# A change to a kernel

A Trainium2 kernel in raw Bass. Each change is traced through the code before it is run; then its result is given, and at the end why.

## The inputs

From the reference program:

~~~python
D_MODEL = 1024
BATCH = 1
SEQ = 512
DEPTH = 1
D_MIX = D_MODEL
DN_WIDTH = D_MIX // 2
DN_HEAD_K = 128
DN_HEAD_V = 128
DN_HEADS = DN_WIDTH // DN_HEAD_V
CONV_WIDTH = 4
CHUNK = 64
DF_WIDTH = D_MIX - DN_WIDTH
DF_HEAD_QK = 64
DF_HEAD_V = 2 * DF_HEAD_QK
DF_HEADS = DF_WIDTH // DF_HEAD_V
Q_BLOCK = 128
EPS = 1e-6
DN_QK = DN_HEADS * DN_HEAD_K
DN_V = DN_HEADS * DN_HEAD_V
DF_QK = DF_HEADS * 2 * DF_HEAD_QK
DF_V = DF_HEADS * DF_HEAD_V
COL_SIZES = (DN_QK, DN_QK, DN_V, DN_V, DN_HEADS, DN_HEADS, DF_QK, DF_QK, DF_V, DF_V)
IN_COLS = sum(COL_SIZES)
COL_OFFSETS = tuple(int(o) for o in np.cumsum(COL_SIZES)[:-1])
N_META = 16
D_FF = 2816
RET_HEADS = 4
RET_DK = 256
RET_DV = 512
RET_CHUNK = 128
ATT_HEADS = 8
ATT_DH = 128
IDX_HEADS = 8
IDX_DH = 64
TOPK_MAX = 256
DSA_QBLOCK = 32
ROPE_THETA = 10000.0
RET_QK = RET_HEADS * RET_DK
RET_V = RET_HEADS * RET_DV
ATT_W = ATT_HEADS * ATT_DH
IDX_Q = IDX_HEADS * IDX_DH
D_IN = sum(IN_SPLITS)
_drawn_inputs = setup_inputs
def setup_inputs(seed=0):
    out = dict(first_inputs(seed))
    for name, value in second_inputs(seed + 1).items():
        if name != "x":
            out[name + "_2"] = value
    return out
def setup_inputs(seed=0):
    import zlib
    import numpy as np
    out = dict(_drawn_inputs(seed))
    spreads = {}
    factors = {'q_gain': 2.765,
     'k_gain': 3.041,
     'lambda_q1': 8.0,
     'lambda_k1': 8.0,
     'lambda_k2': 21.64,
     'df_out_gain': 2.93,
     'ffn1_norm_2': 5.893,
     'mix_norm_2': 4.23,
     'ffn2_norm_2': 7.811,
     'final_norm_2': 8.269,
     'lambda_q2': 3.98}
    for name, (base, spread) in spreads.items():
        noise = np.random.default_rng([zlib.crc32(name.encode()), seed]).standard_normal(out[name].shape)
        drawn = base * np.exp(spread * noise) if base else spread * noise
        out[name] = __import__('jax').numpy.asarray(drawn.astype(out[name].dtype))
    for name, factor in factors.items():
        out[name] = (out[name] * factor).astype(out[name].dtype)
    return out
~~~

## The kernel

This version passes the check below. Parts that the changes do not touch are left out, as marked.

~~~python
from contextlib import ExitStack
import numpy as np
import concourse.bass as bass
from concourse import mybir
F32 = mybir.dt.float32
F32R = mybir.dt.float32r
ALU = mybir.AluOpType
ACT = mybir.ActivationFunctionType
AX = mybir.AxisListType
P = 128
D = 1024
KD = D // P
T = 512
M = 16
# ... lines 15 to 17 left out
NQ = T // P
# ... lines 19 to 26 left out
CH = 64
# ... lines 28 to 40 left out
def results():
    r = []
    add = lambda key, blocks=0: r.append((key, blocks))
# ... lines 44 to 48 left out
            add(("hn", i))
    add(("ab",), 1)
    add(("ab_t",))
# ... lines 52 to 80 stand in the diff
        aside()
        for c in range(2):
# ... lines 83 to 89 stand in the diff
    assert point == POINTS * NQ
    while point < LAST_POINT:
        aside()
# ... lines 93 to 124 left out
    for hd in range(RET_H):
# ... lines 126 to 133 left out
        for kt in range(NQ + 1):
# ... lines 135 to 163 left out
def norms_after(j):
    return (2 * (j - 9), 2 * (j - 9) + 1) if j >= 9 else ()
POINTS = 18
# ... lines 167 to 174 stand in the diff
def dense_points():
    units, points = aside_units(), []
    for count, first, last in STRETCHES:
        share = [SHARE[p % POINTS] for p in range(first, last + 1)]
# ... lines 179 to 220 left out
PAIR_STEPS = 2 * NQ
# ... lines 222 to 227 left out
def att_head(s):
    pair, j, _ = att_step(s)
# ... lines 230 to 236 left out
    for key, _ in projection_keys(g):
# ... lines 238 to 245 left out
def done_beside(s):
    units, keys = beside(s), dict(projection_keys(0))
    last = {u[0]: u for u in projection_units(0)}
    return [(u[0], keys[u[0]]) for u in units if u == last[u[0]]]
def fill_places():
    units, complete = {}, {}
    for g in range(ATT_H // 2):
        todo = projection_units(g + 1)
        cost, places, before = sum(u[3] for u in todo), 2 * PAIR_STEPS, 0
        for u in todo:
            at = 2 * PAIR_STEPS * g + before * places // cost
# ... lines 257 to 262 left out
def filled(at):
    return [(key, dict(projection_keys(key[1] if key[0] != "ga" else ATT_H // 2))[key]) for key in FILLED.get(at, [])]
RESULTS = results()
ROTATED = [k for k, _ in RESULTS if k[0] in ("ik", "iq", "aq", "ak")]
PLACE = {}
# ... lines 268 to 274 stand in the diff
    elif _key in ASIDE_DENSE:
        _p = {("dv", 1): (2, 2), ("dqk", 4): (0, 1), ("dz", 1): (0, 1), ("dz", 3): (0, 1), ("dqk", 5): (2, 1)}.get(_key, (4, 1))
    elif _key in [("ho", i) for i in LATE_HEADS]:
        _p = (6 + LATE_HEADS.index(_key[1]), 1)
    elif _key[0] == "wo":
        _p = ([4, 0, 1, 2, 5, 6, 7, 3][_key[1]], 1)
    elif _key[0] in ("qkv", "ab", "ab_t"):
# ... lines 282 to 288 left out
    elif _key[0] in ("aq", "ak", "av", "AS", "AP", "AV") or _key[0] == "ga" and _key[1] >= 4:
# ... lines 290 to 295 left out
    elif _key[0] in ("PT", "PV"):
# ... lines 297 to 308 left out
for _key, _n in RESULTS:
# ... lines 310 to 313 left out
    elif _key[0] in ("dv", "rv"):
        READY[_key] = ("used", _b + 4)
    elif _key[0] in ("hn", "ho"):
# ... lines 317 to 324 left out
def constants():
    i = np.arange(P)
    s, c = i[:, None], i[None, :]
    same = (s // CH) == (c // CH)
    parts = {
        "ident": s == c,
        "ones": s == s + 0 * c,
# ... lines 332 to 343 stand in the diff
    out, at = [], 0
    for name, m in parts.items():
        CONST[name] = (at, at + m.shape[1])
        at += m.shape[1]
        out.append(np.broadcast_to(m, (P, m.shape[1])).astype(np.float32))
# ... lines 349 to 366 left out
    for hd in range(RET_H):
# ... lines 368 to 378 left out
class Own:
    def __init__(self, engine, sem):
        self.engine, self.sem, self.count, self.last = engine, sem, 0, None
    def own(self, ins):
        self.count += 1
        ins.then_inc(self.sem, 1)
        self.last = (self.sem, self.count)
    def sig(self, ins, sem, value):
        ins.then_inc(sem, 1)
        self.last = (sem, value)
    def sync(self):
        self.engine.wait_ge(*self.last)
def build(nc, w_dram, x_dram, meta_dram, const_dram, small_dram, rot_dram, dec_dram, out_dram):
    with ExitStack() as ctx:
        def sb(name, shape, dt=F32, scope=ctx):
            return scope.enter_context(nc.sbuf_tensor(name, shape, dt))
# ... lines 395 to 420 left out
        with ExitStack() as scope:
            fb = lambda name, shape, dt=F32, scope=scope: sb(name, shape, dt, scope)
            qkv = fb("qkv", [P, 12, T])
            dsz = fb("dsz", [P, 4, T])
            dqk = fb("dqk", [P, 8, T])
            dv = fb("dv", [P, NQ, T])
# ... lines 427 to 433 stand in the diff
            Pm = [Sx[i][0] for i in range(2)]
            PTs = fb("prob_t", [P, T])
            sz = qkv[:, 4:12, 0:2 * P].rearrange("p (a j) t -> p a j t", a=2)
            mx = [fb(f"mx{i}", [P, 2]) for i in range(2)]
            sums_ = [fb(f"sum{i}", [P, 2]) for i in range(2)]
            ab = fb("ab", [P, NQ, 8])
            tA = fb("tA", [P, NQ, 4])
            tB = fb("tB", [P, NQ, 4])
# ... lines 442 to 450 stand in the diff
            f_hi = sb("f_hi", [P, KF, TT], F32R, scope)
            f_lo = sb("f_lo", [P, KF, TT], F32R, scope)
        with ExitStack() as mix:
# ... lines 454 to 502 left out
        s_res = sem("result_ready")
        s_evac = {p: sem(f"evac_bank{p[0]}_{p[1]}") for p in sorted({(a, b) for a, b, _ in PLACE.values()})}
# ... lines 505 to 520 left out
        s_dn = sem("delta_vector")
        s_da = sem("delta_scalar")
# ... lines 523 to 554 left out
        def K(name):
            a, b = CONST[name]
            return const[:, a:b] if b <= N_KEPT else const1[:, a - N_KEPT:b - N_KEPT]
# ... lines 558 to 560 left out
        def wait_result(eng, key):
            kind, value = READY[key]
            eng.wait_ge({"used": s_used, "summed": s_sqd, "result": s_res}[kind], value)
        def evac_at(key):
            bank, n, count = PLACE[key]
            return s_evac[bank, n], count
        def wait_evac(eng, key):
            eng.wait_ge(*evac_at(key))
# ... lines 569 to 580 stand in the diff
            for j in range(RING):
                if j:
# ... lines 583 to 592 left out
        def _(act):
            A = Own(act, s_a)
            made = {"w": 0, "sq": 0, "rs": 0, "x": 0, "table": None}
            def w_split(upto):
                while made["w"] < min(upto + 1, BLOCKS_PADDED):
# ... lines 598 to 601 left out
                    nc.scalar.activation(w_hi[b % RING][:], w_raw[b % RING][:], ACT.Copy).then_inc(s_hi, 1)
# ... lines 603 to 613 left out
            def squares_chunk(n):
                q = made["sq"]
                act.wait_ge(s_sqd, q - KD - 1)
                nc.scalar.activation(heads(square[q % 2][:, 0:T]), qkv[:, 0:4, n * P:n * P + P], ACT.Square).then_inc(s_sq, 1)
# ... lines 618 to 646 left out
            def ffn(i, c0):
# ... lines 648 to 652 left out
                def w_next(b, g, per):
# ... lines 654 to 656 left out
                    nc.scalar.activation(w_hi[b % RING][:], w_raw[b % RING][:], ACT.Copy).then_inc(s_hi, 1)
                made["table"] = None
                def pair(g, first):
                    for j in range(2):
# ... lines 661 to 667 left out
                        nc.scalar.activation(f_hi[:, g * 2 + (first + j), c0:TT], xt[j][:, c0:TT], ACT.Copy).then_inc(s_xhi, 1)
# ... lines 669 to 675 left out
                if i == 1:
                    for j in range(KD + 1):
                        if j < KD:
                            w_split(b1 + 3 * j + RING - 1)
                        if j:
                            wait_evac(act, ("down", i, j - 1))
                            nc.scalar.activation(x_hi[:, j - 1, :], h[:, j - 1, :], ACT.Copy, scale=sml("mix_gain", j - 1)).then_inc(s_uhi, 1)
# ... lines 683 to 698 left out
            for k in range(KD):
                if k % 2 == 0:
                    act.wait_ge(s_x[k // 2], 16)
                nc.scalar.activation(mixed_hi[:, k, :], h[:, k, TQ], ACT.Copy, scale=sml("norm_gain", k)).then_inc(s_uhi, 1)
# ... lines 703 to 742 left out
            A.sig(nc.scalar.activation(lamt[:, 2:4], slot(("lam",))[:, 0:2], ACT.Exp), *evac_at(("lam",)))
            da = [1]
# ... lines 745 to 751 stand in the diff
                chains(p)
                for key in ASIDE_DENSE:
                    if dense_done(key) == p:
                        name, j = key
                        if name == "dv":
                            for i in range(2):
                                wait_result(act, ("dv", i))
                                A.sig(nc.scalar.activation(dv[:, 2 * i:2 * i + 2, :].rearrange("p a c -> p (a c)"),
                                                           slot(("dv", i))[:, :], ACT.Copy), *evac_at(("dv", i)))
                            continue
                        wait_result(act, key)
                        src, dst = slot(key)[:, 0:T], (dsz if name == "dz" else dqk)[:, j % 8, :]
                        if name == "z":
                            src, dst = src.rearrange("p (a t) -> p a t", a=2), sz[:, :, j, :]
                        A.sig(nc.scalar.activation(dst, src, ACT.Copy), *evac_at(key))
                w_split(BLOCK[ASIDE_DENSE[0]] + aside_blocks(p + 1) + RING - 1)
            def chains(p):
# ... lines 769 to 800 left out
                if e is not None:
                    w = (e % NQ + 1) * P
                    key = ("PT", e // NQ, e % NQ)
                    if e:
                        wait_result(act, ("PV", (e - 1) // NQ, (e - 1) % NQ))
# ... lines 806 to 833 stand in the diff
            squares_chunk(3)
            wait_evac(act, ("PV", DF_H - 1, NQ - 1))
# ... lines 836 to 858 left out
            def rotate(key, half, w, heads=None):
# ... lines 860 to 865 left out
                for p in heads or range(0, P, 2 * half):
                    for a, b in ((p, p + half), (p + half, p)):
                        if w == T:
                            ins = nc.scalar.activation(square[i % 2][a:a + half, 0:T], slot(key)[b:b + half, 0:T], ACT.Copy)
                        else:
                            ins = nc.scalar.activation(halves(square[i % 2][:])[a:a + half], ps_all(key)[b:b + half], ACT.Copy)
# ... lines 872 to 876 left out
            for j in range(4):
# ... lines 878 to 880 left out
                if j == 0:
                    wait_evac(act, ("ik",))
                    nc.scalar.activation(ik[0:64, :], ik[64:128, :], ACT.Copy).then_inc(s_ik, 1)
            def pack(at):
                for c, part in ((0, x2_hi), (16, x2_hi), (32, x2_lo)):
                    nc.scalar.activation(xm[:, :, c:c + 16], part[:, :, at:at + 16], ACT.Copy).then_inc(s_xm, 1)
# ... lines 887 to 1024 left out
        def _(dve):
# ... lines 1026 to 1061 left out
            for k in range(KD):
# ... lines 1063 to 1065 left out
                nc.vector.scalar_tensor_tensor(mixed_lo[:, k, :], h[:, k, TQ], sml("norm_gain", k), mixed_hi[:, k, :].bitcast(F32),
                                               ALU.mult, ALU.subtract).then_inc(s_ulo, 1)
            for k in range(1, KD):
# ... lines 1069 to 1071 left out
                ins = nc.vector.tensor_tensor(squares0[0], squares0[0], squares0[k], ALU.add)
# ... lines 1073 to 1101 left out
            for j in range(12):
# ... lines 1103 to 1113 left out
                for i in (1, 2, 3):
                    V.sync()
                    ins = nc.vector.scalar_tensor_tensor(qkv[:, j, i:T], ps[:, 0:T - i], cw(3 - i), qkv[:, j, i:T],
# ... lines 1117 to 1138 left out
            V.own(nc.vector.tensor_tensor(tA[:], tA[:], g[:], ALU.max))
            V.sync()
            V.sig(nc.vector.tensor_scalar(tB[:], g[:], 0.0, None, ALU.max), s_g, 1)
            for i in norms_after(12):
                head_norm(i)
            dve.wait_ge(s_da, 1)
            V.own(nc.vector.tensor_tensor(tB[:], tB[:], tA[:], ALU.add))
# ... lines 1146 to 1154 stand in the diff
                V.sig(ins, s_dn, dn[0])
            def per_token(ap):
# ... lines 1157 to 1163 stand in the diff
                V.sig(nc.vector.scalar_tensor_tensor(dst, dqk[:, i - 4, :], sml("df_gain"), rs[r % 2][:, 0:T], ALU.mult, ALU.mult),
                      s_rsd, r + 1)
                made["rs"] += 1
# ... lines 1167 to 1172 left out
            def aside():
                p = point[0]
                point[0] += 1
                for i in norm_at(p, 3):
                    head_norm(8 + i)
                for i, first in HO_POINT.items():
                    if p == first + 3 and i < 4:
                        chunk_scaled(i)
                    elif p == first + 3:
                        head_scaled(i, dqk[:, i - 4, :])
                if p < DF_START or (p - DF_START) % 2 == 0:
                    return
                e = df_at(p, 1)
                if e is not None:
                    j, n, i = e // NQ, e % NQ, e % 2
                    w = (n + 1) * P
                    dve.wait_ge(s_dfa, 2 * e + 2)
                    V.own(nc.vector.reciprocal(sums_[i][:], sums_[i][:]))
                    V.sync()
                    V.own(nc.vector.tensor_scalar(sums_[i][:, 1:2], sums_[i][:, 1:2], lamt[:, 5:6], None, ALU.mult))
                    V.sync()
                    V.own(nc.vector.tensor_scalar(Sx[i][1][:, 0:w], Sx[i][1][:, 0:w], sums_[i][:, 1:2], None, ALU.mult))
                    V.sync()
                    V.sig(nc.vector.scalar_tensor_tensor(Pm[i][:, 0:w], Sx[i][0][:, 0:w], sums_[i][:, 0:1], Sx[i][1][:, 0:w],
                                                         ALU.mult, ALU.add), s_dfp, e + 1)
                s = df_at(p, 0)
                if s is not None:
                    j, n, i = s // NQ, s % NQ, s % 2
                    w = (n + 1) * P
                    key = ("S", j, n)
                    if s >= 2:
                        wait_result(dve, ("PT", (s - 2) // NQ, (s - 2) % NQ))
                    wait_result(dve, key)
                    for c in range(2):
                        ins = nc.vector.tensor_tensor_reduce(Sx[i][c][:, 0:w], slot(key)[:, c * 512:c * 512 + w],
                                                             K("causal")[:, T - w:T], 1.0, NEG, ALU.add, ALU.max, mx[i][:, c:c + 1])
                        V.own(ins) if c == 0 else V.sig(ins, *evac_at(key))
                    V.sync()
                    V.sig(nc.vector.tensor_scalar(mx[i][:], mx[i][:], -1.0, None, ALU.mult), s_df, 2 + s)
                e = df_at(p, 3)
                if e is not None:
                    j, n = e // NQ, e % NQ
                    key = ("PV", j, n)
# ... lines 1216 to 1284 stand in the diff
                    spread(n + 1)
                aside()
                wait_evac(dve, ("u", n))
# ... lines 1288 to 1309 stand in the diff
            dve.wait_ge(s_silu, 8 + 1)
            def head_out(i):
                def maker(dst, m):
                    src = qkv[:, i, :] if i < 4 else dqk[:, i - 4, :] if i in HO_POINT else dst
# ... lines 1314 to 1354 left out
            def ffn(i, c0):
# ... lines 1356 to 1361 left out
                def pair(g, first):
                    for j in range(2):
# ... lines 1364 to 1378 left out
                        nc.vector.tensor_tensor(f_lo[:, g * 2 + f, c0:TT], xt[j][:, c0:TT],
                                                f_hi[:, g * 2 + f, c0:TT].bitcast(F32), ALU.subtract).then_inc(s_xlo, 1)
# ... lines 1381 to 1406 left out
                for j in range(KD - 1 if i == 2 else KD):
                    down(("down", i, j), j, 0, w)
                    if i == 1:
                        dve.wait_ge(s_uhi, KD + j + 1)
                        nc.vector.scalar_tensor_tensor(x_lo[:, j, :], h[:, j, :], sml("mix_gain", j), x_hi[:, j, :].bitcast(F32),
                                                       ALU.mult, ALU.subtract).then_inc(s_ulo, 1)
# ... lines 1413 to 1493 left out
            for s in range(IX_STEPS):
# ... lines 1495 to 1498 left out
                for a in range(2):
                    V.sync()
                    before = K("causal")[:, T - w:T] if (j, a) == (0, 0) else score[n - 1][:, 0:w]
                    ins = nc.vector.scalar_tensor_tensor(score[n - 1][:, 0:w], relu[s % 2][:, a, 0:w], iw[:, n, 2 * j + a:2 * j + a + 1],
# ... lines 1503 to 1568 left out
            for hd in range(RET_H):
# ... lines 1570 to 1586 left out
                for kt in range(NQ + 1):
# ... lines 1588 to 1591 left out
                    if kt < NQ:
                        ins = nc.vector.tensor_tensor(rst[:, kt, q0:T], slot(key)[:, 0:w], dec[:, d0:d0 + w], ALU.mult)
                    else:
                        ins = nc.vector.tensor_tensor(rstm[0:M, 0:w], slot(key)[0:M, 0:w], dec[0:M, 0:w], ALU.mult)
# ... lines 1596 to 1646 left out
        def _(pe):
            done = {"sq": 0, "acc": 0}
            def begin(key):
                for last in FREE[key]:
                    wait_evac(pe, last)
                return slot(key)
            def mm(out, lhsT, rhs, start, stop):
                return nc.tensor.matmul(out, lhsT, rhs, start=start, stop=stop)
# ... lines 1655 to 1671 left out
            def total(key, n, w):
# ... lines 1673 to 1680 left out
                m.then_inc(s_res, 1)
# ... lines 1682 to 1696 left out
            for j in range(12):
                dense(("qkv", j), [(0, 0, T)], unscaled, made_before=0 if j == 0 else None, made=s_ulo)
                if j == 1:
                    pe.wait_ge(s_const, 16)
                    pe.wait_ge(s_acc, 1)
                    mm(begin(("norm", 0))[:, 0:T], K("ones"), squares0[0], True, True).then_inc(s_res, 1)
# ... lines 1703 to 1705 left out
            def few_t(name, count, src):
# ... lines 1707 to 1710 left out
                m.then_inc(s_res, 1)
# ... lines 1712 to 1718 left out
            ps = begin(("lam",))
            mm(ps[:, 0:2], K("ones")[0:64], lamt[0:64, 0:2], True, True).then_inc(s_res, 1)
            def four(key, f):
                ps = begin(key)
# ... lines 1723 to 1729 stand in the diff
                for key, u in [unit for at, unit in zip(DENSE_POINTS, ASIDE_UNITS) if at == p]:
                    if u == 0:
                        begin(key)
                        if key[0] == "dv":
                            begin(("dv", 0))
# ... lines 1735 to 1757 left out
                if s is not None:
# ... lines 1759 to 1763 left out
                    m.then_inc(s_res, 1)
                e = df_at(p, 2)
                if e is not None:
# ... lines 1767 to 1770 left out
                        m = nc.tensor.transpose(ps[:, kt * P:kt * P + P], Pm[i][:, kt * P:kt * P + P], K("ident"))
                    m.then_inc(s_res, 1)
                e = df_at(p, 3)
                if e is not None:
                    j, n, i = e // NQ, e % NQ, e % 2
                    wait_evac(pe, ("PT", j, n))
                    ps = begin(("PV", j, n))
                    for kt in range(n + 1):
# ... lines 1779 to 1817 stand in the diff
                aside()
                for c in range(2):
                    rr = slice(c * CH, c * CH + CH)
                    i = 2 * n + c
# ... lines 1822 to 1845 stand in the diff
            def out_part(j, first, last):
                key, b = ("wo", j), BLOCK[("wo", j)]
                if first == 0:
                    begin(key)
# ... lines 1850 to 1866 left out
            def ffn(i, parts):
# ... lines 1868 to 1923 left out
                def total_half(a):
# ... lines 1925 to 1927 left out
                    mm(ps[:, 0:256], K("ones"), square[1][:, a * 256:a * 256 + 256], True, True).then_inc(s_res, 1)
                down(KD - 1, 0, ("down", i, "first half"), [(0, M, middle)], False).then_inc(s_res, 1)
# ... lines 1930 to 1962 left out
            def unit(key, n, k, _):
# ... lines 1964 to 1991 left out
                if (n, k) == (NQ - 1, KD - 1):
                    m.then_inc(s_res, 1)
# ... lines 1994 to 1996 left out
            for s in range(IX_STEPS):
# ... lines 1998 to 2003 left out
                m.then_inc(s_res, 1)
# ... lines 2005 to 2010 left out
            for s in range(ATT_STEPS + 2):
                if s < ATT_STEPS:
# ... lines 2013 to 2021 left out
                    m.then_inc(s_res, 1)
                for piece in FILL.get(2 * s, []):
                    unit(*piece)
                if 1 <= s <= ATT_STEPS:
# ... lines 2026 to 2029 left out
                    nc.tensor.transpose(ps[0:M, 0:P], Ax[i][:, 0:M], K("ident"))
                    for kt in range(n + 1):
                        m = nc.tensor.transpose(ps[:, (kt + 1) * P:(kt + 2) * P], Ax[i][:, M + kt * P:M + kt * P + P], K("ident"))
                    m.then_inc(s_res, 1)
                for piece in FILL.get(2 * s + 1, []):
                    unit(*piece)
                if s >= 2:
# ... lines 2037 to 2046 left out
                    m.then_inc(s_res, 1)
# ... lines 2048 to 2050 left out
            for hd in range(RET_H):
# ... lines 2052 to 2058 left out
                for kt in range(NQ + 1):
# ... lines 2060 to 2065 left out
                    m.then_inc(s_res, 1)
# ... lines 2067 to 2070 left out
                for d in range(4):
# ... lines 2072 to 2076 left out
                    m.then_inc(s_res, 1)
# ... lines 2078 to 2082 left out
                for j in range(KD):
# ... lines 2084 to 2092 left out
                    m.then_inc(s_used if j % 2 else s_res, 1)
# ... lines 2094 to 2101 left out
        def _(pool):
            with pool.Fori(0, BLOCKS_PADDED // RING) as i:
                for j in range(RING):
                    pool.wait_ge(s_hi, i * RING + (j + 1))
                    for p in range(LO_PIECES):
                        piece = slice(p * 1024 // LO_PIECES, (p + 1) * 1024 // LO_PIECES)
                        nc.gpsimd.tensor_tensor(w_lo[j][:, piece], w_raw[j][:, piece], w_hi[j][:, piece].bitcast(F32),
                                                ALU.subtract).then_inc(s_lo, 1)
def stream(inp):
# ... lines 2111 to 2121 left out
    for at in (o[0], o[1], o[2]):
# ... lines 2123 to 2127 left out
    for name, j in ASIDE_DENSE:
        if name == "dv":
            wide(w_in[:, o[8]:o[9]])
        else:
            at = {"dqk": o[6], "dz": o[9], "z": o[3]}[name] + j * P
# ... lines 2133 to 2165 left out
    for hd in range(RET_H):
# ... lines 2167 to 2229 left out
~~~

## The check

Each version is built for the chip and then run in the instruction-level simulator with its race detector on. The run must end, and the outputs must be finite and agree with the reference within bounds. A version can fail by a data race, a semaphore race, a deadlock, NaN or inf, wrong values, a read of memory that it has not written, or a refusal by the build. The simulator fills memory that was never written with NaN and refuses most reads of bytes that still belong to an earlier tile.

## Change 1, to the kernel above

~~~diff
--- before.py
+++ after.py
@@ -52,29 +52,30 @@
     for i in norms_after(12):
         add(("hn", i))
     add(("lam",))
-    point = -1
+    point = FIRST_POINT
     def aside():
         nonlocal point
         for key in aside_results(point):
             add(key, 4 if key == ("dv", 1) else 1 if key in ASIDE_DENSE else 0)
         point += 1
     aside()
+    add(("sm",))
+    aside()
     for n in range(NQ):
-        for k in ("gcb", "beb", "sm"):
+        for k in ("gcb", "N0", "A0"):
             add((k, n))
         aside()
-        for k in ("N0", "A0"):
-            add((k, n))
         aside()
-        for k in ("T1", "kt", "vt"):
-            add((k, n))
+        add(("U0", n))
         aside()
         for l in range(5):
-            add(("Y", n, l))
+            add(("Z", n, l))
+            if l:
+                add(("Tt", n, l))
             aside()
-            if l < 4:
-                add(("dT", n, l))
             add(("dU", n, l))
+            if l < 2:
+                add((("kt", "vt")[l], n))
             aside()
         for k in ("u", "wT"):
             add((k, n))
@@ -83,7 +84,8 @@
             if (n, c) != (0, 0):
                 add(("wS", n, c))
             aside()
-            add(("o", n, c))
+            if c:
+                add(("o", n))
             if (n, c) != (NQ - 1, 1):
                 add(("dS", n, c))
             aside()
@@ -167,8 +169,9 @@
 ASIDE_DENSE = [("dqk", 0), ("dqk", 4)] + [("dz", j) for j in range(4)] + [("dv", 1)] + \
     [("dqk", j + c) for j in range(1, 4) for c in (0, 4)] + [("z", j) for j in range(4)]
 DF_START = 2 * POINTS
-SHARE = [4, 3, 2] + [1, 2] * 5 + [1, 2, 2, 2, 3]
-STRETCHES = [(14, -1, -1), (82, 0, 38), (16, 39, 46), (16, 47, 54), (32, 55, 70)]
+SHARE = [3, 3, 1] + [1, 2] * 5 + [1, 2, 2, 2, 2]
+FIRST_POINT = -2
+STRETCHES = [(8, -2, -2), (6, -1, -1), (82, 0, 38), (16, 39, 46), (16, 47, 54), (32, 55, 70)]
 LAST_POINT = DF_START + 2 * (DF_STEPS - 1) + 8
 def aside_units():
     return [(key, u) for key in ASIDE_DENSE for u in range(32 if key[0] == "dv" else 8)]
@@ -268,7 +271,7 @@
 FREE = {}
 _bank, _count, _main, _delta, _first = {}, {}, 1, 0, 0
 for _key, _ in RESULTS:
-    if _key[0] in ("gcb", "beb", "sm", "N0", "A0", "T1", "Y", "dT", "dU", "kt", "vt", "u", "wT", "wS", "o", "dS") or \
+    if _key[0] in ("sm", "gcb", "N0", "A0", "U0", "Z", "Tt", "dU", "kt", "vt", "u", "wT", "wS", "o", "dS") or \
             _key[0] == "hn" or _key[0] == "ho" and _key[1] in HO_POINT:
         _p = (5 + _delta % 3, 1)
         _delta += 1
@@ -332,12 +335,10 @@
         "ones64": (s // 64) == (c // 64),
         "tri": same & (s <= c),
         "suffix": same & (s > c),
-        "chunk0": (s < CH) & (c == c),
-        "chunk1": (s >= CH) & (c == c),
     }
     for l in range(6):
         w = 2 ** l
-        parts[f"join{l}"] = (s // (2 * w) == c // (2 * w)) & (s % (2 * w) < w) & (c % (2 * w) >= w)
+        parts[f"join{l}"] = (s // (2 * w) == c // (2 * w)) & (s % (2 * w) >= w) & (c % (2 * w) < w)
     causal = np.zeros((P, T), np.float32)
     causal[:, T - P:] = np.where(c > s, np.float32(NEG), np.float32(0))
     parts = {"ident": parts.pop("ident"), "ones": parts.pop("ones"), "causal": causal, **parts}
@@ -427,7 +428,7 @@
             with ExitStack() as after:
                 mixed_hi = fb("mixed_hi", [P, KD, T], F32R, after)
                 mixed_lo = fb("mixed_lo", [P, KD, T], F32R, after)
-            state = fb("state", [P, 4, P])
+            state0 = fb("state", [P, 4, P])
             work = [fb(f"dn_{name}", [P, 4, P]) for name in DN_WORK[:-2]]
             work += [x[:, 0:T].rearrange("p (h c) -> p h c", h=4) for x in xt]
             Sx = [[fb(f"score{i}{c}", [P, T]) for c in range(2)] for i in range(2)]
@@ -442,9 +443,9 @@
             beta = fb("beta", [P, NQ, 4])
             g = fb("g", [P, NQ, 4])
             nea = fb("nea", [P, 4])
-            sm = fb("sm", [P, 16])
-            esm = fb("esm", [P, 16])
-            cb = fb("cb", [P, 4])
+            sm = fb("sm", [P, 4, NQ, 4])
+            esm = fb("esm", [P, 4, NQ, 4])
+            cb = fb("cb", [P, NQ, 4])
             lamt = fb("lamt", [P, 8])
             const1 = fb("const1", [P, N_CONST - N_KEPT])
         with ExitStack() as scope:
@@ -569,12 +570,13 @@
         def slot(key):
             bank, n, _ = PLACE[key]
             return psum[bank // 2][:, bank % 2 * 512:(bank % 2 + n) * 512]
-        DT, qg, AT, N, U, Tm, Ns_a, Ns_b, Y, kdec, kbg, u = work
-        EG, kb, Ns, Sd, wT, vnew, vb, gB, bB = qg, Ns_a, (Ns_a, Ns_b), kbg, Tm, u, DT, Y, Ns_a
+        DT, qg, AT, N, U, Tm, Ns_a, Ns_b, Z, kdec, kbg, u = work
+        EG, DTt, Ns, Sd, wT, vnew, vb, gB = qg, Ns_a, (Ns_a, Ns_b), kbg, Tm, u, DT, Z
+        state = [state0, Ns_b]
         def heads(ap):
             return ap.rearrange("p (h c) -> p h c", h=4)
-        DNV = ["gB", "dt", "qg", "U", "Ns0", "Ns1", "Ns2", "Ns3", "Ns4"]
-        dnv = lambda name, n: n * len(DNV) + DNV.index(name) + 1
+        DNV = ["gB", "dt", "T", "Ns0", "qg", "Ns1", "Ns2", "Ns3", "Ns4"]
+        dnv = lambda name, n: n * len(DNV) + DNV.index(name) + 2
         block = ctx.enter_context(nc.Block())
         @block.sync
         def _(sp):
@@ -745,7 +747,7 @@
             def dsig(ins):
                 da[0] += 1
                 A.sig(ins, s_da, da[0])
-            point = [-1]
+            point = [FIRST_POINT]
             def aside():
                 p = point[0]
                 point[0] += 1
@@ -806,28 +808,28 @@
                     wait_result(act, key)
                     A.sig(nc.scalar.activation(PTs[:, 0:w], slot(key)[:, 0:w], ACT.Copy), *evac_at(key))
             aside()
+            wait_evac(act, ("sm",))
+            dsig(nc.scalar.activation(esm[:], sm[:], ACT.Exp))
+            aside()
             for n in range(NQ):
                 act.wait_ge(s_dn, dnv("dt", n))
+                dsig(nc.scalar.activation(DTt[:], DTt[:], ACT.Exp, scale=-1.0))
                 dsig(nc.scalar.activation(DT[:], DT[:], ACT.Exp))
                 A.sig(nc.scalar.activation(EG[:].rearrange("p h c -> p (h c)"), slot(("gcb", n))[:, 0:T], ACT.Exp), *evac_at(("gcb", n)))
-                wait_evac(act, ("sm", n))
-                dsig(nc.scalar.activation(esm[:], sm[:], ACT.Exp))
                 for _ in range(3):
                     aside()
                 for l in range(5):
-                    wait_result(act, ("Y", n, l))
-                    A.sig(nc.scalar.activation(Y[:].rearrange("p h c -> p (h c)"), slot(("Y", n, l))[:, 0:T], ACT.Copy), *evac_at(("Y", n, l)))
+                    wait_result(act, ("Z", n, l))
+                    A.sig(nc.scalar.activation(Z[:].rearrange("p h c -> p (h c)"), slot(("Z", n, l))[:, 0:T], ACT.Copy), *evac_at(("Z", n, l)))
                     aside()
                     aside()
                 wait_result(act, ("u", n))
                 A.sig(nc.scalar.activation(u[:].rearrange("p h c -> p (h c)"), slot(("u", n))[:, 0:T], ACT.Copy), *evac_at(("u", n)))
+                for _ in range(4):
+                    aside()
+                wait_result(act, ("o", n))
+                A.sig(nc.scalar.activation(qkv[:, 0:4, n * P:n * P + P], heads(slot(("o", n))[:, 0:T]), ACT.Copy), *evac_at(("o", n)))
                 aside()
-                for c in range(2):
-                    aside()
-                    wait_result(act, ("o", n, c))
-                    A.sig(nc.scalar.activation(qkv[:, 0:4, n * P + c * CH:n * P + c * CH + CH],
-                                         slot(("o", n, c))[:, 0:4 * CH].rearrange("p (h c) -> p h c", h=4), ACT.Copy), *evac_at(("o", n, c)))
-                    aside()
             while point[0] < LAST_POINT:
                 aside()
             A.sync()
@@ -1146,9 +1148,9 @@
             V.own(nc.vector.tensor_scalar(beta[:], beta[:], 1.0, None, ALU.add))
             V.sync()
             V.own(nc.vector.reciprocal(beta[:], beta[:]))
-            V.own(nc.vector.scalar_tensor_tensor(g[:], tB[:], -1.0, nea[:].unsqueeze(1).broadcast_to([P, NQ, 4]), ALU.mult, ALU.mult))
+            V.sig(nc.vector.scalar_tensor_tensor(g[:], tB[:], -1.0, nea[:].unsqueeze(1).broadcast_to([P, NQ, 4]), ALU.mult, ALU.mult), s_dn, 1)
             V.sync()
-            dn = [0]
+            dn = [1]
             def dsig(ins, name, n):
                 dn[0] += 1
                 assert dn[0] == dnv(name, n), (name, n)
@@ -1157,7 +1159,7 @@
                 return ap.unsqueeze(2).broadcast_to([P, 4, P])
             def per_head(name):
                 return K(name).unsqueeze(1).broadcast_to([P, 4, P])
-            point = [-1]
+            point = [FIRST_POINT]
             def head_scaled(i, dst):
                 r = made["rs"]
                 dve.wait_ge(s_rs, r + 1)
@@ -1216,69 +1218,72 @@
                     wait_result(dve, key)
                     V.sig(nc.vector.tensor_copy(dqk[:, j, n * P:n * P + P], slot(key)[:, 0:P]), *evac_at(key))
             def spread(n):
-                V.own(nc.vector.tensor_copy(bB[:], per_token(beta[:, n, :])))
-                dsig(nc.vector.tensor_copy(gB[:], per_token(g[:, n, :])), "gB", n)
+                dsig(nc.vector.tensor_copy(gB[:], per_token(sm[:, 0, n, :])), "gB", n)
+            aside()
+            wait_result(dve, ("sm",))
+            V.sig(nc.vector.tensor_copy(sm[:].rearrange("p a n h -> p (a n h)"), slot(("sm",))[:, 0:16 * NQ]), *evac_at(("sm",)))
+            V.sync()
+            spread(0)
             aside()
             for n in range(NQ):
                 tok = slice(n * P, n * P + P)
-                V.sync()
                 if n == 1:
+                    V.sync()
                     wait_evac(dve, ("lam",))
                     V.own(nc.vector.scalar_tensor_tensor(lamt[:, 4:5], lamt[:, 2:3], LAMBDA_INIT, lamt[:, 3:4], ALU.add, ALU.subtract))
                     V.sync()
                     V.own(nc.vector.tensor_scalar(lamt[:, 5:6], lamt[:, 4:5], -1.0, None, ALU.mult))
-                if n == 0:
-                    spread(0)
-                wait_result(dve, ("sm", n))
-                V.sig(nc.vector.tensor_copy(sm[:], slot(("sm", n))[:, 0:16]), *evac_at(("sm", n)))
-                V.sync()
-                for hd in range(4):
-                    ins = nc.vector.tensor_scalar(DT[:, hd, :], slot(("gcb", n))[:, hd * P:hd * P + P], sm[:, hd:hd + 1], 0.0,
-                                                  ALU.subtract, ALU.min)
-                    if hd < 3:
-                        V.own(ins)
-                    else:
-                        dsig(ins, "dt", n)
-                V.sig(nc.vector.tensor_tensor(kb[:], qkv[:, 4:8, tok], heads(slot(("beb", n))[:, 0:T]), ALU.mult), *evac_at(("beb", n)))
-                wait_evac(dve, ("gcb", n))
-                V.own(nc.vector.tensor_tensor(DT[:], DT[:], per_head("tri"), ALU.mult))
-                dsig(nc.vector.tensor_tensor(qg[:], qkv[:, 0:4, tok], EG[:], ALU.mult), "qg", n)
-                aside()
+                wait_result(dve, ("gcb", n))
+                V.sync()
+                V.own(nc.vector.tensor_tensor(DTt[:], heads(slot(("gcb", n))[:, 0:T]), per_token(sm[:, 0, n, :]), ALU.subtract))
+                V.sync()
+                V.own(nc.vector.tensor_scalar(DT[:], DTt[:], 0.0, None, ALU.min))
+                V.sync()
+                dsig(nc.vector.tensor_scalar(DTt[:], DTt[:], 0.0, None, ALU.max), "dt", n)
                 aside()
                 wait_result(dve, ("N0", n))
-                V.sync()
-                V.sig(nc.vector.tensor_tensor(N[:], heads(slot(("N0", n))[:, 0:T]), DT[:], ALU.mult), *evac_at(("N0", n)))
-                V.sync()
-                V.own(nc.vector.tensor_tensor(U[:], N[:], per_head("join0"), ALU.mult))
-                V.sync()
-                dsig(nc.vector.scalar_tensor_tensor(U[:], U[:], -1.0, per_head("ident"), ALU.mult, ALU.add), "U", n)
-                wait_result(dve, ("A0", n))
-                V.sig(nc.vector.tensor_tensor(AT[:], heads(slot(("A0", n))[:, 0:T]), DT[:], ALU.mult), *evac_at(("A0", n)))
-                wait_result(dve, ("T1", n))
-                V.sig(nc.vector.tensor_copy(Tm[:].rearrange("p h c -> p (h c)"), slot(("T1", n))[:, 0:T]), *evac_at(("T1", n)))
-                V.sync()
+                V.sig(nc.vector.tensor_tensor(N[:], heads(slot(("N0", n))[:, 0:T]), per_token(beta[:, n, :]), ALU.mult), *evac_at(("N0", n)))
+                dve.wait_ge(s_da, 2 + 2 * n + 1)
+                V.sync()
+                V.own(nc.vector.tensor_tensor(N[:], N[:], DTt[:], ALU.mult))
+                V.sync()
+                V.own(nc.vector.tensor_tensor(Tm[:], N[:], per_head("join0"), ALU.mult))
+                V.sync()
+                dsig(nc.vector.scalar_tensor_tensor(Tm[:], Tm[:], -1.0, per_head("ident"), ALU.mult, ALU.add), "T", n)
+                dsig(nc.vector.tensor_tensor(Ns[0][:], N[:], per_head("join1"), ALU.mult), "Ns0", n)
                 aside()
-                dsig(nc.vector.tensor_tensor(Ns[0][:], N[:], per_head("join1"), ALU.mult), "Ns0", n)
+                wait_result(dve, ("U0", n))
+                V.sig(nc.vector.tensor_copy(U[:].rearrange("p h c -> p (h c)"), slot(("U0", n))[:, 0:T]), *evac_at(("U0", n)))
+                aside()
                 for l in range(5):
+                    if l == 0:
+                        dve.wait_ge(s_da, 2 + 2 * n + 2)
+                        V.own(nc.vector.tensor_tensor(DT[:], DT[:], per_head("tri"), ALU.mult))
+                        wait_result(dve, ("A0", n))
+                        V.sync()
+                        V.sig(nc.vector.tensor_tensor(AT[:], heads(slot(("A0", n))[:, 0:T]), DT[:], ALU.mult), *evac_at(("A0", n)))
+                        wait_evac(dve, ("gcb", n))
+                        dsig(nc.vector.tensor_tensor(qg[:], qkv[:, 0:4, tok], EG[:], ALU.mult), "qg", n)
+                    else:
+                        wait_result(dve, ("Tt", n, l))
+                        V.sig(nc.vector.tensor_copy(Tm[:].rearrange("p h c -> p (h c)"), slot(("Tt", n, l))[:, 0:T]), *evac_at(("Tt", n, l)))
                     if l < 4:
                         dsig(nc.vector.tensor_tensor(Ns[(l + 1) % 2][:], N[:], per_head(f"join{l + 2}"), ALU.mult), f"Ns{l + 1}", n)
+                    aside()
+                    aside()
+                    wait_result(dve, ("dU", n, l))
+                    V.sync()
+                    V.sig(nc.vector.tensor_tensor(U[:], U[:], heads(slot(("dU", n, l))[:, 0:T]), ALU.subtract), *evac_at(("dU", n, l)))
                     if l == 0:
-                        dve.wait_ge(s_da, 1 + 2 * n + 2)
-                        V.own(nc.vector.tensor_tensor(cb[:], esm[:, 0:4], beta[:, n, :], ALU.mult))
+                        if n == 0:
+                            V.own(nc.vector.tensor_tensor(cb[:], esm[:, 0], beta[:], ALU.mult))
+                            V.sync()
                         wait_result(dve, ("kt", n))
-                        V.sync()
-                        V.own(nc.vector.tensor_tensor(kdec[:], heads(slot(("kt", n))[:, 0:T]), per_token(esm[:, 4:8]), ALU.mult))
-                        V.sig(nc.vector.tensor_tensor(kbg[:], heads(slot(("kt", n))[:, 0:T]), per_token(cb[:]), ALU.mult), *evac_at(("kt", n)))
+                        V.own(nc.vector.tensor_tensor(kdec[:], heads(slot(("kt", n))[:, 0:T]), per_token(esm[:, 1, n, :]), ALU.mult))
+                        V.sig(nc.vector.tensor_tensor(kbg[:], heads(slot(("kt", n))[:, 0:T]), per_token(cb[:, n, :]), ALU.mult), *evac_at(("kt", n)))
+                    elif l == 1:
                         wait_result(dve, ("vt", n))
                         V.sig(nc.vector.tensor_tensor(vb[:], heads(slot(("vt", n))[:, 0:T]), per_token(beta[:, n, :]), ALU.mult), *evac_at(("vt", n)))
-                    aside()
-                    aside()
-                    if l < 4:
-                        wait_result(dve, ("dT", n, l))
-                        V.sig(nc.vector.tensor_tensor(Tm[:], Tm[:], heads(slot(("dT", n, l))[:, 0:T]), ALU.subtract), *evac_at(("dT", n, l)))
-                    wait_result(dve, ("dU", n, l))
-                    V.sig(nc.vector.tensor_tensor(U[:], U[:], heads(slot(("dU", n, l))[:, 0:T]), ALU.subtract), *evac_at(("dU", n, l)))
-                    V.sync()
                 wait_result(dve, ("wT", n))
                 V.sig(nc.vector.tensor_copy(wT[:].rearrange("p h c -> p (h c)"), slot(("wT", n))[:, 0:T]), *evac_at(("wT", n)))
                 if n + 1 < NQ:
@@ -1288,22 +1293,22 @@
                 for c in range(2):
                     rr = slice(c * CH, c * CH + CH)
                     i = 2 * n + c
+                    old, new = state[i % 2], state[(i + 1) % 2]
                     if i:
                         wait_result(dve, ("wS", n, c))
                         V.sig(nc.vector.tensor_tensor(vnew[rr], u[rr], heads(slot(("wS", n, c))[rr, 0:T]), ALU.subtract), *evac_at(("wS", n, c)))
+                    last = i == 2 * NQ - 1
+                    if i and not last:
+                        V.own(nc.vector.tensor_tensor(Sd[:], old[:], per_token(esm[:, 2 + c, n, :]), ALU.mult))
+                        V.sync()
                     aside()
-                    if i == 2 * NQ - 1:
-                        aside()
-                        continue
-                    if i:
-                        V.own(nc.vector.tensor_tensor(Sd[:], state[:], per_token(esm[:, 8 + 4 * c:12 + 4 * c]), ALU.mult))
+                    if not last:
+                        wait_result(dve, ("dS", n, c))
+                        if i:
+                            V.sig(nc.vector.tensor_tensor(new[:], Sd[:], heads(slot(("dS", n, c))[:, 0:T]), ALU.add), *evac_at(("dS", n, c)))
+                        else:
+                            V.sig(nc.vector.tensor_copy(new[:].rearrange("p h c -> p (h c)"), slot(("dS", n, c))[:, 0:T]), *evac_at(("dS", n, c)))
                         V.sync()
-                    wait_result(dve, ("dS", n, c))
-                    if i:
-                        V.sig(nc.vector.tensor_tensor(state[:], Sd[:], heads(slot(("dS", n, c))[:, 0:T]), ALU.add), *evac_at(("dS", n, c)))
-                    else:
-                        V.sig(nc.vector.tensor_copy(state[:].rearrange("p h c -> p (h c)"), slot(("dS", n, c))[:, 0:T]), *evac_at(("dS", n, c)))
-                    V.sync()
                     aside()
             while point[0] < LAST_POINT:
                 aside()
@@ -1723,7 +1728,7 @@
                 for hd in range(4):
                     m = f(ps[:, hd * P:hd * P + P], hd)
                 m.then_inc(s_res, 1)
-            point = [-1]
+            point = [FIRST_POINT]
             def aside():
                 p = point[0]
                 point[0] += 1
@@ -1779,39 +1784,41 @@
                         m = mm(ps[:, 0:P], dv[:, kt, j * P:j * P + P], PTs[:, kt * P:kt * P + P], kt == 0, kt == n)
                     m.then_inc(s_res, 1)
             aside()
+            pe.wait_ge(s_dn, 1)
+            ps = begin(("sm",))
+            for i, (name, rows) in enumerate((("tri", slice(0, P)), ("suffix", slice(0, P)), ("ones", slice(0, CH)), ("ones", slice(CH, P)))):
+                m = mm(ps[:, 4 * NQ * i:4 * NQ * (i + 1)], K(name)[rows], g[rows].rearrange("p n h -> p (n h)"), True, True)
+            m.then_inc(s_res, 1)
+            aside()
             for n in range(NQ):
                 tok = slice(n * P, n * P + P)
                 pe.wait_ge(s_dn, dnv("gB", n))
-                four(("gcb", n), lambda o, hd: mm(o, gB[:, hd, :], K("tri"), True, True))
-                four(("beb", n), lambda o, hd: mm(o, bB[:, hd, :], K("ident"), True, True))
-                ps = begin(("sm", n))
-                for i, name in enumerate(("tri", "suffix", "chunk0", "chunk1")):
-                    m = mm(ps[:, 4 * i:4 * i + 4], K(name), g[:, n, :], True, True)
-                m.then_inc(s_res, 1)
-                aside()
-                pe.wait_ge(s_dn, dnv("qg", n))
-                four(("N0", n), lambda o, hd: mm(o, qkv[:, 4 + hd, tok], kb[:, hd, :], True, True))
+                four(("gcb", n), lambda o, hd: nc.tensor.transpose(o, gB[:, hd, :], K("ident")))
+                four(("N0", n), lambda o, hd: mm(o, qkv[:, 4 + hd, tok], qkv[:, 4 + hd, tok], True, True))
                 four(("A0", n), lambda o, hd: mm(o, qkv[:, 4 + hd, tok], qkv[:, hd, tok], True, True))
                 aside()
-                pe.wait_ge(s_dn, dnv("U", n))
-                four(("T1", n), lambda o, hd: nc.tensor.transpose(o, U[:, hd, :], K("ident")))
-                four(("kt", n), lambda o, hd: nc.tensor.transpose(o, qkv[:, 4 + hd, tok], K("ident")))
-                four(("vt", n), lambda o, hd: nc.tensor.transpose(o, qkv[:, 8 + hd, tok], K("ident")))
+                aside()
+                pe.wait_ge(s_dn, dnv("T", n))
+                four(("U0", n), lambda o, hd: nc.tensor.transpose(o, Tm[:, hd, :], K("ident")))
                 aside()
                 for l in range(5):
                     pe.wait_ge(s_dn, dnv(f"Ns{l}", n))
+                    wait_evac(pe, ("dU", n, l - 1) if l else ("U0", n))
+                    four(("Z", n, l), lambda o, hd: mm(o, Ns[l % 2][:, hd, :], U[:, hd, :], True, True))
                     if l:
-                        wait_evac(pe, ("dT", n, l - 1))
-                    four(("Y", n, l), lambda o, hd: mm(o, Ns[l % 2][:, hd, :], Tm[:, hd, :], True, True))
+                        four(("Tt", n, l), lambda o, hd: nc.tensor.transpose(o, U[:, hd, :], K("ident")))
                     aside()
-                    wait_evac(pe, ("Y", n, l))
+                    wait_evac(pe, ("Z", n, l))
                     if l:
-                        wait_evac(pe, ("dU", n, l - 1))
-                    if l < 4:
-                        four(("dT", n, l), lambda o, hd: mm(o, U[:, hd, :], Y[:, hd, :], True, True))
-                    four(("dU", n, l), lambda o, hd: mm(o, Y[:, hd, :], U[:, hd, :], True, True))
+                        wait_evac(pe, ("Tt", n, l))
+                    four(("dU", n, l), lambda o, hd: mm(o, Tm[:, hd, :], Z[:, hd, :], True, True))
+                    if l == 0:
+                        four(("kt", n), lambda o, hd: nc.tensor.transpose(o, qkv[:, 4 + hd, tok], K("ident")))
+                    elif l == 1:
+                        four(("vt", n), lambda o, hd: nc.tensor.transpose(o, qkv[:, 8 + hd, tok], K("ident")))
                     aside()
                 wait_evac(pe, ("dU", n, 4))
+                wait_evac(pe, ("kt", n))
                 wait_evac(pe, ("vt", n))
                 four(("u", n), lambda o, hd: mm(o, U[:, hd, :], vb[:, hd, :], True, True))
                 four(("wT", n), lambda o, hd: mm(o, kbg[:, hd, :], U[:, hd, :], True, True))
@@ -1822,24 +1829,24 @@
                     if i:
                         wait_evac(pe, ("dS", (i - 1) // 2, (i - 1) % 2))
                         wait_evac(pe, ("wT", n))
-                        ps = begin(("wS", n, c))
+                        four(("wS", n, c), lambda o, hd: mm(o, wT[:, hd, :], state[c][:, hd, :], True, True))
+                    aside()
+                    wait_evac(pe, ("wS", n, c) if i else ("u", n))
+                    if c:
+                        pe.wait_ge(s_dn, dnv("qg", n))
+                        ps = begin(("o", n))
                         for hd in range(4):
-                            m = mm(ps[:, hd * P:hd * P + P], wT[:, hd, :], state[:, hd, :], True, True)
+                            for e in range(2):
+                                if 2 * n + e:
+                                    mm(ps[:, hd * P + e * CH:hd * P + e * CH + CH], state[e][:, hd, :], qg[:, hd, e * CH:e * CH + CH], True, False)
+                            if n:
+                                m = mm(ps[:, hd * P:hd * P + P], vnew[:, hd, :], AT[:, hd, :], False, True)
+                            else:
+                                for e in range(2):
+                                    m = mm(ps[:, hd * P + e * CH:hd * P + e * CH + CH], vnew[:, hd, :], AT[:, hd, e * CH:e * CH + CH], e == 0, True)
                         m.then_inc(s_res, 1)
-                    aside()
-                    if i:
-                        wait_evac(pe, ("wS", n, c))
-                    else:
-                        wait_evac(pe, ("u", n))
-                    vn = vnew if i else u
-                    ps = begin(("o", n, c))
-                    for hd in range(4):
-                        if i:
-                            mm(ps[:, hd * CH:hd * CH + CH], state[:, hd, :], qg[:, hd, rr], True, False)
-                        m = mm(ps[:, hd * CH:hd * CH + CH], vn[:, hd, :], AT[:, hd, rr], i == 0, True)
-                    m.then_inc(s_res, 1)
                     if i < 2 * NQ - 1:
-                        four(("dS", n, c), lambda o, hd: mm(o, kdec[rr, hd, :], vn[rr, hd, :], True, True))
+                        four(("dS", n, c), lambda o, hd: mm(o, kdec[rr, hd, :], vnew[rr, hd, :], True, True))
                     aside()
             while point[0] < LAST_POINT:
                 aside()
~~~

### Trace

1. Hunks in order.
- `results()`: a single `("sm",)`; per n gcb/N0/A0, U0, Z, Tt, dU, kt, vt and one `("o", n)`; start point -2.
- `SHARE`, `STRETCHES`: dense units over the points.
- `_p`: delta keys rotate over banks 5 to 7.
- Constants: chunk0/chunk1 dropped, join masks made lower triangular.
- Buffers: `state0`; `sm` and `esm` [P,4,NQ,4]; `cb` [P,NQ,4].
- Aliases: `DTt = Ns_a`, `state = [state0, Ns_b]`; `DNV` list, `dnv` offset 2.
- ACT: `esm` once, exp of `DTt`, Z copies, one `o` copy per n.
- DVE: `g` signals s_dn 1; `spread` from `sm`; new N/Tm/U chain; old/new state.
- PE: `sm` matmuls, transposes for gcb/U0/Tt, `o` over two chunks in one bank.

2. Do the points agree? PE has 3 asides before the l loop, 10 in it, 1 after wT (that call is visible on DVE) and 4 in the c loop: 18. DVE also makes 3+10+1+4. ACT makes 3+10+4+1. Two asides before the loop take -2 to 0, so `assert point == POINTS * NQ` is met at 72. Stretch units: 8+6+82+16+16+32 = 160. `ASIDE_DENSE` needs 8 dqk × 8 + 4 dz × 8 + 32 + 4 z × 8 = 160. `SHARE` has 3+10+5 = 18 entries. The bodies of `dense_points` and `aside_blocks` are left out.

3. Semaphore values. `g` raises s_dn to 1 and `dn = [1]`. For n=0: gB 2, dt 3, T 4, Ns0 5, qg 6, Ns1 7 to Ns4 10; gB(1) is 9+0+2 = 11. The DVE code issues them in that order. The last n ends at 27+8+2 = 37. For s_da, `da=[1]`, esm makes 2, DTt makes 3+2n and DT 4+2n. DVE waits `2 + 2 * n + 1` and `+ 2`, which match. PE result order agrees with `results()` from sm through dS.

4. Does the start-up wait in a cycle? PE runs aside(-2), waits s_dn 1, issues sm, then aside(-1). DVE runs aside(-2), waits sm, copies it, signals gB, then aside(-1). ACT waits the sm evacuation and reads `sm`. The printed parts show no cycle. `cb` reads esm after s_da ≥ 4, above the 2 of esm.

5. Can the Ns_b/state alias be overwritten early? DVE writes `Ns[1]` at l=0 of n+1, after waiting for A0(n+1) on PE. PE issued `o(n)` and wS(n,1) before that, and the Trainium skill ("TensorE: Matmul & The Clock Gate") states that matmuls complete in program order. So the reads of state[1] are over. dS(n,1) writes state0 while `o(n)` reads it: `o` precedes dS on PE and DVE waits for dS. Closed. `Sd` reads `old` on DVE itself, after `V.sync()`.

6. Are DTt and Ns[0] safe? ACT exponentiates DTt after dt; DVE waits 3+2n, multiplies it into N, and writes `Ns[0]` after later syncs. DT is read for AT at l=0, and vb overwrites it at l=1. EG/qg is written by ACT after dt(n), which follows gcb(n) and so PE's `o(n-1)`. ACT reads gcb only after DVE's PSUM read has completed. Z is rewritten at l+1 only after Z(l+1), behind dU(l) on PE. Tm is rewritten after Tt(l), behind dU(l-1). These close.

7. Does the algebra hold? DTt at row i, column j is exp(-max(G_j - G_i, 0)), so N is beta_i k_i·k_j exp(G_i - G_j) under the lower join masks. Tm = I - N∘join0, and U0 is its transpose. Z = Ns^T U, and dU = Tm^T Z = U Ns^T U, which is subtracted from U: the transposed form of T - T Ns T. Closed.

8. `sm`: four matmuls write columns 0:16, 16:32, 32:48 and 48:64 of one bank. The last two take `ones` rows 0:64 and 64:128, giving the chunk totals. Nothing accumulates, so repeated starts cost no data. But rows 0:64 and rows 64:128 are different row tiles writing one bank with no wait between them; the skill page on PSUM says such writes can collide. Only queue order stands between them, so a bank conflict is possible here; whether the race detector models it is not shown.

9. `o(n)` accumulation for n=1, hd=0. `slot(("o", n))` is one 512-column bank.
- e=0: `mm(ps[:, 0:64], state[0]..., qg..., True, False)` writes columns 0:64 and sets their bits.
- e=1: `mm(ps[:, 64:128], state[1]..., True, False)` is another start in the same bank and all the same quadrants (M=128).
- Then `mm(ps[:, hd * P:hd * P + P], vnew..., AT..., False, True)` covers 0:128 without start.

Do the bits of columns 0:64 survive the e=1 start? By the PSUM page, the first flag clears the bits over the whole 2 KiB bank in the written quadrants, keeping data, and a later matmul without it overwrites where the bit is clear. So after e=1 only 64:128 are set. The vnew product adds in 64:128 and overwrites 0:64. The `state[0]` × qg term of chunk 0 is lost.

10. Same at n=0: the e loop skips e=0 and starts columns 64:128 with state[1]. Then `for e in range(2)` issues `e == 0` as start on 0:64, clearing the bits of 64:128; the e=1 product with start False overwrites 64:128. The chunk 1 state term is lost. For n=3, hd=3 the columns are 384:448 and 448:512, with the same loss as at n=1. The removed code started and finished each 64-column group before starting the next, so it had no such overlap.

11. Does anything later restore the term? ACT copies `slot(("o", n))` straight into qkv. The next head's starts clear bits but keep data, so the loss stays as written. Every value is finite, because each column was written. The lost term is the whole inter-chunk contribution of the recurrent state in seven of eight chunks; head normalisation cannot bring it back.

12. Remaining places. SBUF: sm and esm grow 192 bytes each and cb 48, while the dropped constants free 1024 bytes. kdec is rewritten at n+1 only after kt(n+1), behind dS(n,1). `ones[64:128]` with `g[64:128]` starts both operands at partition 64, a row-tile start.

13. Ranking: the lost state term in `o` follows from issue order alone and occurs on every schedule. The row-tile conflict in sm is earlier but only possible. The forecast is a completed run with finite output that misses the reference; the remaining doubt is the unseen bounds and how the start flag is modelled over a bank.

Verdict before the run: it gives wrong values (chance of passing: 17 in 100).

### Result

The version failed with a data race.

~~~text
PsumBankConflict: PSUM bank conflict (core 0): PE WRITE(slot3) and the earlier PE WRITE(slot3) both use PSUM bank 7, partitions 0-31, and nothing orders them: the earlier instruction is PE instruction #353 and engine PE is only synchronized with PE instructions through #326. PSUM collision: two Tensor Engine matmuls from different row tiles (stationary operands at SBUF partitions 0 and 64, tiling mode 64x128) write the same PSUM bank quadrant (partitions 0-127 and 0-127) without ordering. The PE array runs different row tiles of one tiling mode concurrently; on trn2 this is NRT error 1004 (PSUM_COLLISION) at 4 or more fp32 columns per matmul and silently wrong sums at 1-2 columns.
Prior Instruction I-5233 :  PE Matmult out=[dt.float32@slot3_set+544:[[1024, 128], [1, 16]]] in=[dt.float32@g_set:[[16, 64], [1, 16]], dt.float32@const_set+128:[[768, 64], [1, 128]]] start_tensor_calc=True stop_tensor_calc=True tile_size=(64, 128) tile_position=(0, 0) 
Current Instruction I-5234 :  PE Matmult out=[dt.float32@slot3_set+560:[[1024, 128], [1, 16]]] in=[dt.float32@g_set+1024:[[16, 64], [1, 16]], dt.float32@const_set+49280:[[768, 64], [1, 128]]] start_tensor_calc=True stop_tensor_calc=True tile_size=(64, 128) tile_position=(64, 0)  update:S[result_ready]++1
~~~

## Trying a fix

Step 8 found it: instructions I-5233 and I-5234 are the two `ones` matmuls of `sm`, row tiles 0 and 64, writing bank 7. The chunk totals need full-row operands. Steps 9 and 10 hold too, so each 64-column group of `o` must finish before the next start.

~~~diff
--- before.py
+++ after.py
@@ -1787,6 +1787,10 @@
             pe.wait_ge(s_dn, 1)
             ps = begin(("sm",))
-            for i, (name, rows) in enumerate((("tri", slice(0, P)), ("suffix", slice(0, P)), ("ones", slice(0, CH)), ("ones", slice(CH, P)))):
-                m = mm(ps[:, 4 * NQ * i:4 * NQ * (i + 1)], K(name)[rows], g[rows].rearrange("p n h -> p (n h)"), True, True)
+            for i, name in enumerate(("tri", "suffix")):
+                mm(ps[:, 4 * NQ * i:4 * NQ * (i + 1)], K(name), g[:].rearrange("p n h -> p (n h)"), True, True)
+            for c in range(2):
+                for r in range(2):
+                    m = mm(ps[r * CH:r * CH + CH, 4 * NQ * (2 + c):4 * NQ * (3 + c)], K("ones64")[:, c * CH:c * CH + CH],
+                           g[:].rearrange("p n h -> p (n h)"), True, True)
             m.then_inc(s_res, 1)
             aside()
@@ -1840,9 +1844,5 @@
                                 if 2 * n + e:
                                     mm(ps[:, hd * P + e * CH:hd * P + e * CH + CH], state[e][:, hd, :], qg[:, hd, e * CH:e * CH + CH], True, False)
-                            if n:
-                                m = mm(ps[:, hd * P:hd * P + P], vnew[:, hd, :], AT[:, hd, :], False, True)
-                            else:
-                                for e in range(2):
-                                    m = mm(ps[:, hd * P + e * CH:hd * P + e * CH + CH], vnew[:, hd, :], AT[:, hd, e * CH:e * CH + CH], e == 0, True)
+                                m = mm(ps[:, hd * P + e * CH:hd * P + e * CH + CH], vnew[:, hd, :], AT[:, hd, e * CH:e * CH + CH], 2 * n + e == 0, True)
                         m.then_inc(s_res, 1)
                     if i < 2 * NQ - 1:
~~~

Columns 0:64 and 64:128 of `ones64` select the two chunks, so every `sm` matmul spans all 128 rows; the split falls on output partitions, where different column tiles may share a bank. No constant, buffer or semaphore count changes. Each `o` group now closes before another start clears bits. The risks are how the build accepts 64-column tiles at partition 64, and a fault elsewhere that the early stop hid. Chance of passing: 77 in 100.

The patched version passed the check.

The run confirms that the `sm` conflict is gone, and its outputs agree within the bounds; the patched version was not run on a chip. It cures the fault. No run tested the `o` hunk alone. It gives up the single 128-column `vnew` product for n above 0, and `sm` takes six matmuls for four. "need full-row operands" is too strong: a wait between the row tiles, or separate banks, would also do. "must finish before the next start" is false: one start on the bank's first matmul also serves.

## Why change 1 failed

The deciding rule is in the message and on the Trainium skill's PSUM page: different row tiles may not write one bank at once, and software must order them. Disjoint columns do not help. Before the change the 128-partition masks `chunk0` and `chunk1` took all of `g`, so no row tiles arose in `sm`. A chip would be harmed too: the page measured error 1004 at 4 or more fp32 columns, and each matmul here writes 16.

The trace in hindsight. Step 8 reached the pair but called it only possible, on the ground that whether the detector models it was not shown; step 13 then ranked it below the sum in `o` and forecast a completed run with finite output, which is false: the run stopped at the `sm` pair. The printed loop has no wait between the matmuls, and the `sm` pair is issued before any `o`, so it is met first. Step 12 noted `ones[64:128]` as a row-tile start and drew nothing from it.

Steps 9 and 10 stand by the PSUM page's clearing rule, though no run showed that fault: the first stopped before `o`, and the patched version has both repairs.

Step 11 is false in "seven of eight chunks". By steps 9 and 10 the state term is lost in chunk 1 at n=0 and in chunk 0 at n=1, 2 and 3: four of the seven chunks that carry it.

To carry over. When a change slices a matmul's contraction into different row tiles, such as partitions 0:64 and 64:128, check whether their products write one PSUM bank with no wait between them; disjoint columns and queue order do not make that safe.
